# A change to a kernel

A Trainium2 kernel in Tile. Each change is traced through the code before it is run; then its result is given, and at the end why.

## The inputs

From the reference program:

~~~python
D_MODEL = 1024
BATCH = 1
SEQ = 512
DEPTH = 1
HEAD_DIM = 64
D_MIX = D_MODEL
D_MIX_A = D_MIX // 2
D_MIX_B = D_MIX - D_MIX_A
N_HEADS_A = D_MIX_A // HEAD_DIM
DIFF_QK_DIM = HEAD_DIM // 2
N_HEADS_B = D_MIX_B // HEAD_DIM
GQA_GROUP = 4
N_KV_B = N_HEADS_B // GQA_GROUP
D_FF = ((8 * D_MODEL // 3 + 127) // 128) * 128
GRID_W = 64
ROPE_THETA = 10000.0
ROPE_AXIS_DIM = HEAD_DIM // 2
N_BUCKETS = 32
MAX_DISTANCE = 128
Q_BLOCK = 128
EPS = 1e-6
COLS_QA = N_HEADS_A * 2 * DIFF_QK_DIM
COLS_KA = N_HEADS_A * 2 * DIFF_QK_DIM
COLS_VA = N_HEADS_A * HEAD_DIM
COLS_QB = N_HEADS_B * HEAD_DIM
COLS_KB = N_KV_B * HEAD_DIM
COLS_VB = N_KV_B * HEAD_DIM
D_IN_PROJ = COLS_QA + COLS_KA + COLS_VA + COLS_QB + COLS_KB + COLS_VB
_first_inputs = first_inputs
_narrow_inputs = first_inputs
CTX_LEN = 256
RET_W = D_MODEL // 2
RET_HEADS = 4
RET_HEAD_DIM = RET_W // RET_HEADS
RET_CHUNK = 128
ROPE_BASE = 10000.0
ROPE_FREQS = RET_HEAD_DIM // 4
FNET_W = D_MODEL // 4
N_BRANCH = 3
def setup_inputs(seed=0):
    out = dict(first_inputs(seed))
    for name, value in second_inputs(seed + 1).items():
        if name != "x":
            out[name + "_2"] = value
    for name, value in third_inputs(seed + 2).items():
        if name != "x":
            out[name + "_3"] = value
    return out
def setup_inputs(seed=0):
    import zlib
    import numpy as np
    out = dict(_drawn_inputs(seed))
    spreads = {}
    factors = {'c_2': 8.0,
     'ctx_2': 8.0,
     'c_ctx_2': 8.0,
     'w_mod_2': 8.0,
     'b_mod_2': 8.0,
     'g_pre_mix_2': 8.0,
     'g_post_mix_2': 8.0,
     'g_pre_mlp_2': 8.0,
     'g_post_mlp_2': 8.0,
     'w_in_2': 8.0,
     'ret_decay_logit_2': 8.0,
     'sgu_w_s_2': 8.0,
     'sgu_b_s_2': 8.0,
     'sgu_norm_2': 8.0,
     'w_branch_a_2': 8.0,
     'w_branch_b_2': 8.0,
     'w_branch_c_2': 8.0,
     'w_out_2': 8.0,
     'w_up_2': 8.0,
     'w_down_2': 8.0,
     'norm_mix_3': 8.0,
     'short_conv_b_3': 64.0,
     'q_norm_3': 8.0,
     'kv_norm_3': 8.0,
     'qk_norm_q_3': 8.0,
     'qk_norm_k_3': 8.0,
     'filt_b3_3': 4.82,
     'hyena_bias_3': 8.0,
     'out_norm_attn_3': 35.385,
     'out_norm_hyena_3': 39.966,
     'norm_ffn_3': 3.982,
     'ffn_conv_b_3': 4.069,
     'w_ple_gate_3': 2.898,
     'ple_norm_3': 64.0}
    for name, (base, spread) in spreads.items():
        noise = np.random.default_rng([zlib.crc32(name.encode()), seed]).standard_normal(out[name].shape)
        drawn = base * np.exp(spread * noise) if base else spread * noise
        out[name] = __import__('jax').numpy.asarray(drawn.astype(out[name].dtype))
    for name, factor in factors.items():
        out[name] = (out[name] * factor).astype(out[name].dtype)
    return out
~~~

## The kernel

This version passes the check below. Parts that the changes do not touch are left out, as marked.

~~~python
import math
from contextlib import ExitStack, contextmanager
import numpy as np
import concourse.bass as bass
import concourse.tile as tile
from concourse import mybir
F32 = mybir.dt.float32
F32R = mybir.dt.float32r
I32 = mybir.dt.int32
AF = mybir.ActivationFunctionType
ALU = mybir.AluOpType
AX = mybir.AxisListType
PSUM = bass.MemoryType.PSUM
T = 512
EPS = 1e-6
LN2 = math.log(2.0)
def f32v(ap):
    return ap.bitcast(F32)
class K:
    NU = 8
    NL = 4
    NW = 3
    BANKS = {"mm": "abcdef", "scores": "ab", "turned": "cd", "out": "ef", "st": "g", "bg": "h", "abcd": "abcd", "ef": "ef"}
    def __init__(self, ctx, tc, D):
        self.tc, self.nc, self.D = tc, tc.nc, D
        self.turn = {}
        E = ctx.enter_context
        self.const = E(tc.tile_pool(name="const", bufs=1))
        self.wp = E(tc.tile_pool(name="wp", bufs=4))
        self.xp = E(tc.tile_pool(name="xp", bufs=1))
        self.tp = E(tc.tile_pool(name="tp", bufs=1))
        self.dr = E(tc.tile_pool(name="dr", bufs=1, space=bass.MemoryType.DRAM))
        self.ps = E(tc.tile_pool(name="ps", bufs=1, space=PSUM))
        nc = self.nc
        self.ident = self.const.tile([128, 128], F32, name="ident")
        nc.sync.dma_start(out=self.ident, in_=D["ident"])
        self.ones = self.const.tile([128, 128], F32, name="ones")
        nc.vector.memset(self.ones, 1.0)
        self.rs_bias = self.const.tile([128, 1], F32, name="rs_bias")
        nc.vector.memset(self.rs_bias, 0.5 * LN2 * (127 - 0.04304))
    def t(self, name, dt=F32):
        return self.tp.tile([128, 512], dt, name=name, tag="u", bufs=self.NU)
    def ld(self, name):
        return self.tp.tile([128, 512], F32, name=name, tag="ld", bufs=self.NL)
    def tx(self, name):
        return f32v(self.keep(name, 16, F32R, self.xp, tag="x"))
    def small(self, name, w, bufs=2):
        return self.tp.tile([128, w], F32, name=name, tag=name, bufs=bufs)
    def keep(self, name, bufs, dt=F32, pool=None, tag=None, w=512):
        return (pool or self.ph).tile([128, w], dt, name=name, tag=tag or name, bufs=bufs)
    @contextmanager
    def phase(self, name):
        old = getattr(self, "ph", None)
        with self.tc.tile_pool(name=name, bufs=1, reuse_waits="tile") as p:
            self.ph = p
            yield
        self.ph = old
    def psum(self, kind="mm"):
        ring = self.BANKS[kind]
        tag = ring[self.turn.get(kind, 0) % len(ring)]
        self.turn[kind] = self.turn.get(kind, 0) + 1
        return self.ps.tile([128, 512], F32, name=tag, tag=tag, bufs=1)
    def mm3(self, out, pairs):
        self.mm3x(out, pairs, True, True)
    def mm3x(self, out, pairs, first, last):
        n = len(pairs)
        for i, (ah, al, bh, bl) in enumerate(pairs):
            mm = self.nc.tensor.matmul
            mm(out, ah, bh, start=(first and i == 0), stop=False)
            mm(out, ah, bl, start=False, stop=False)
            mm(out, al, bh, start=False, stop=(last and i == n - 1))
    def weight(self, src, n, nk):
        nc = self.nc
        raw = self.wp.tile([128, 1024], F32, name="wraw", tag="wraw", bufs=self.NW)
        nc.sync.dma_start(out=raw[:, :n], in_=src)
        hi = self.wp.tile([128, 1024], F32R, name="whi", tag="whi", bufs=self.NW)
        nc.scalar.activation(hi[:, :n], raw[:, :n], AF.Copy)
        lo = self.wp.tile([128, 1024], F32R, name="wlo", tag="wlo", bufs=self.NW)
        nc.vector.tensor_sub(lo[:, :n], raw[:, :n], f32v(hi[:, :n]))
        w = n // nk
        return [(hi[:, k * w:(k + 1) * w], lo[:, k * w:(k + 1) * w]) for k in range(nk)]
    def weight_bg(self, src):
        nc = self.nc
        raw = self.ph.tile([128, 512], F32, name="bwr", tag="bwr", bufs=2)
        nc.sync.dma_start(out=raw, in_=src)
        hi = self.ph.tile([128, 512], F32R, name="bwh", tag="bwh", bufs=2)
        nc.scalar.activation(hi, raw, AF.Copy)
        lo = self.ph.tile([128, 512], F32R, name="bwl", tag="bwl", bufs=2)
        nc.gpsimd.tensor_sub(lo, raw, f32v(hi))
        return hi, lo
    def split_act(self, x, name, bufs, scale=None):
        nc = self.nc
        pool = self.xp if name == "x" else self.ph
        hi = self.keep(name + "h", bufs, F32R, pool, tag=name)
        lo = self.keep(name + "l", bufs, F32R, pool, tag=name)
        if scale is None:
            nc.scalar.activation(hi, x, AF.Copy)
            nc.vector.tensor_sub(lo, x, f32v(hi))
        else:
            nc.scalar.activation(hi, x, AF.Copy, scale=scale)
            nc.vector.scalar_tensor_tensor(out=lo, in0=x, scalar=scale, in1=f32v(hi), op0=ALU.mult, op1=ALU.subtract)
        return hi, lo
    def rsqrt(self, p, w, scale):
        nc = self.nc
        m, y, u, r = (self.tp.tile([128, 64], F32, name=n, tag="rs4" if n != "rr" else "rsr", bufs=4 if n != "rr" else 6) for n in ("rm", "ry", "ru", "rr"))
        m, y, u, r = (t[:, :w] for t in (m, y, u, r))
        nc.vector.tensor_scalar(out=m, in0=p, scalar1=scale, scalar2=EPS, op0=ALU.mult, op1=ALU.add)
        nc.scalar.activation(y, m.bitcast(I32), AF.Exp, scale=-0.5 * LN2 / 2 ** 23, bias=self.rs_bias)
        for c, o in ((1.50017, y), (1.5, r)):
            nc.vector.tensor_mul(u, y, y)
            nc.vector.scalar_tensor_tensor(out=u, in0=u, scalar=-0.5, in1=m, op0=ALU.mult, op1=ALU.mult)
            nc.vector.scalar_tensor_tensor(out=o, in0=u, scalar=c, in1=y, op0=ALU.add, op1=ALU.mult)
        return r
    def tok_sums(self, st, s, ind, n, nq=4):
        for q in range(nq):
            self.nc.tensor.matmul(st[:, q * n:q * n + n], s[:, q * 128:q * 128 + 128], ind[:, :n], start=True, stop=True)
    def rows(self, r, kind="mm"):
        p = self.psum(kind)
        for q in range(4):
            self.nc.tensor.transpose(p[:, q * 128:q * 128 + 128], r[:, q:q + 1].to_broadcast([128, 128]), self.ident)
        return p
    def head_rows(self, r, split, kind="mm"):
        nc = self.nc
        e = self.t("hr").rearrange("p (q w) -> p q w", q=4)
        n = r.shape[2]
        if split:
            for i in range(2):
                nc.gpsimd.tensor_copy(e[:, :, i * 64:i * 64 + 64].rearrange("p q (h d) -> p q h d", h=2), r.unsqueeze(3).to_broadcast([128, 4, 2, 32]))
        else:
            nc.gpsimd.tensor_copy(e.rearrange("p q (h d) -> p q h d", h=n), r.unsqueeze(3).to_broadcast([128, 4, n, 128 // n]))
        p = self.psum(kind)
        for q in range(4):
            nc.tensor.transpose(p[:, q * 128:q * 128 + 128], e[:, q], self.ident)
        return p
    def rstd(self, acc, dim=1024):
        st = self.psum("st")
        self.tok_sums(st, acc, self.ones, 1)
        return self.rsqrt(st[:, :4], 4, 1.0 / dim)
    def on_rows(self, r):
        rb = self.keep("rb", 2, pool=self.xp)
        self.nc.scalar.activation(rb, self.rows(r), AF.Copy)
        return rb
    def sumsq(self, sqs):
        acc = sqs[0]
        for s in sqs[1:]:
            acc = self.acc_sq(acc, s, False)
        return acc
    def feed_start(self, g):
        self.fg, self.facc, self.fx = g, None, []
        self.fres = self.dr.tile([8, 128, 512], F32, name="resid", tag="resid", bufs=2)
    def feeder(self, g):
        self.feed_start(g)
        return lambda c, x: self.feed(x)
    def feed(self, x):
        nc = self.nc
        c = len(self.fx)
        self.fx.append(self.split_act(x, "x", 16, self.fg[:, c:c + 1]))
        nc.sync.dma_start(out=self.fres[c], in_=x)
        self.facc = self.acc_sq(self.facc, self.sq(x), c >= 6)
    def feed_end(self):
        r = self.rstd(self.facc)
        return self.fx, (self.on_rows(r), r), self.fres
    def load_x(self, res, c):
        x = self.ld("xo")
        self.nc.sync.dma_start(out=x, in_=res[c])
        return x
    def sq(self, x):
        s = self.t("sq")
        self.nc.scalar.activation(s, x, AF.Square)
        return s
    def gains(self, key, n, pool=None):
        g = (pool or self.ph).tile([128, n], F32, name="g_" + key)
        self.nc.sync.dma_start(out=g, in_=self.D[key])
        return g
    def ffn_silu(self, inp, wg, wu, wd, on_chunk):
        nc = self.nc
        xhl, (rb, rtok), res = inp
        xs = []
        for c in range(8):
# ... lines 180 to 183 left out
        for gi, gn in enumerate((8, 7, 7)):
            hs = []
            for j in range(j0, j0 + gn):
                W = self.weight(self.D[wg][j], 1024, 8)
                pg = self.psum()
                self.mm3(pg, [W[k] + xhl[k] for k in range(8)])
                W = self.weight(self.D[wu][j], 1024, 8)
                pu = self.psum()
                self.mm3(pu, [W[k] + xhl[k] for k in range(8)])
                gt = self.t("gt")
                nc.vector.tensor_mul(gt, pg, rb)
                th = self.t("th")
                nc.scalar.activation(th, gt, AF.Tanh, scale=0.5)
                ut = self.t("ut")
                nc.vector.tensor_mul(ut, pu, rb)
                s = self.t("s")
                nc.vector.scalar_tensor_tensor(out=s, in0=th, scalar=1.0, in1=gt, op0=ALU.add, op1=ALU.mult)
# ... lines 201 to 203 left out
            for c in range(8):
                W = self.weight(self.D[wd][c][:, j0 * 128:(j0 + gn) * 128], gn * 128, gn)
# ... lines 206 to 214 left out
    def bias_rows(self):
        nc = self.nc
        tb = self.ph.tile([32, 8], F32, name="tb")
        nc.sync.dma_start(out=tb, in_=self.D["rel_bias"])
        d1 = self.dr.tile([8, 1024], F32, name="be1")
        d2 = self.dr.tile([128, 8, 1024], F32, name="be2")
        for i in range(2):
            oh = self.ld("oh")
            nc.sync.dma_start(out=oh[:32], in_=self.D["onehot"][:, i * 512:(i + 1) * 512])
            p = self.psum()
            nc.tensor.matmul(p[:8], tb, oh[:32], start=True, stop=True)
            e = self.t("be")
            nc.vector.tensor_scalar(out=e[:8], in0=p[:8], scalar1=-1.0, scalar2=None, op0=ALU.mult)
# ... lines 228 to 230 left out
    def neg_lam(self):
        nc = self.nc
        w = self.ph.tile([128, 4, 32], F32, name="lamv")
        for i, n in enumerate(("lambda_q1", "lambda_k1", "lambda_q2", "lambda_k2")):
            nc.sync.dma_start(out=w[:, i], in_=self.D[n].to_broadcast([128, 32]))
        pr = self.ph.tile([128, 2, 32], F32, name="lamp")
        nc.vector.tensor_mul(pr[:, 0], w[:, 0], w[:, 1])
        nc.vector.tensor_mul(pr[:, 1], w[:, 2], w[:, 3])
        s = self.ph.tile([128, 2], F32, name="lams")
        nc.vector.reduce_sum(s, pr, axis=AX.X)
        e = self.ph.tile([128, 2], F32, name="lame")
        nc.scalar.activation(e, s, AF.Exp)
        d = self.ph.tile([128, 1], F32, name="lamd")
        nc.vector.tensor_sub(d, e[:, 1:2], e[:, 0:1])
        r = self.ph.tile([128, 1], F32, name="lamr")
        nc.vector.tensor_scalar(out=r, in0=d, scalar1=-(0.8 - 0.6 * math.exp(-0.0)), scalar2=None, op0=ALU.add)
        return r
    def proj(self, src, xhl, nk=8, kind="mm"):
        W = self.weight(src, nk * 128, nk)
        p = self.psum(kind)
        self.mm3(p, [W[k] + xhl[k] for k in range(nk)])
        return p
    def attend(self, heads):
        nc = self.nc
        fin, pv = None, None
        for unit, vt, odd, dst, done in heads + [(None,) * 5]:
            ps_ = []
            for q in range(4):
# ... lines 259 to 261 left out
                fin = (f2, ps_) if unit else None
                if pv:
                    self.values(pv, q)
            if pv:
                self.fold(pv[0], pv[3], pv[4])
                if pv[5]:
                    pv[5]()
            pv = [None, ps_, vt, odd, dst, done] if unit else None
    def values(self, pv, kc):
        nc = self.nc
        if kc == 0:
            pv[0] = self.psum("out")
        o, ps_, vt = pv[:3]
        pt = self.psum("turned")
        for q in range(4):
            nc.tensor.transpose(pt[:, q * 128:(q + 1) * 128], ps_[q][:, kc * 128:(kc + 1) * 128], self.ident)
        hi = self.keep("pth", 4, F32R, tag="pt")
        lo = self.keep("ptl", 4, F32R, tag="pt")
        nc.scalar.activation(hi, pt, AF.Copy)
        nc.vector.tensor_sub(lo, pt, f32v(hi))
        nc.tensor.matmul(o, vt[kc], hi, start=(kc == 0), stop=False)
        nc.tensor.matmul(o, vt[kc], lo, start=False, stop=(kc == 3))
    def fold(self, o, odd, dst):
        nc = self.nc
        a, b = (slice(64, 128), slice(0, 64)) if odd else (slice(0, 64), slice(64, 128))
        c = self.t("fold")
        nc.scalar.activation(c[a], o[b], AF.Copy)
        nc.vector.tensor_add(dst[a], o[a], c[a])
    def soft(self, p, mx, sm, e=None):
        e = e or self.tx("e")
        self.nc.scalar.activation(e, p, AF.Exp, scale=-1.0, bias=mx, accum_out=sm)
        return e
    def parts(self, f, name, scale=None):
        nc = self.nc
        hl = self.keep("hl", 1, F32R, w=1024).rearrange("p (a w) -> p a w", a=2)
        if scale is None:
            nc.scalar.activation(hl[:, 0], f, AF.Copy)
            nc.vector.tensor_sub(hl[:, 1], f, f32v(hl[:, 0]))
        else:
            nc.scalar.activation(hl[:, 0], f, AF.Copy, scale=scale)
            nc.vector.scalar_tensor_tensor(out=hl[:, 1], in0=f, scalar=scale, in1=f32v(hl[:, 0]), op0=ALU.mult, op1=ALU.subtract)
        d = self.dr.tile([128, 2, 512], F32, name=name, tag=name, bufs=4)
        nc.sync.dma_start(out=d, in_=f32v(hl))
        return d
    def part_rows(self, d, part, row, dims):
        return bass.AP(tensor=d.tensor, offset=d.offset + row * 1024 + part * 512, ap=[[s * 1024, n] for s, n in dims] + [[1, 512]])
    def v_tokens(self, src, xhl, vt, rtok, nh):
        nc = self.nc
        for half in range(2):
            pv = [self.psum() for _ in range(4)]
            for k0, kn in ((0, 3), (3, 3), (6, 2)):
                W = self.weight(src[half][:, k0 * 320:(k0 + kn) * 320], kn * 320, kn)
                for q in range(4):
                    s = slice(q * 128, (q + 1) * 128)
                    self.mm3x(pv[q][:, :320], [(xhl[k0 + k][0][:, s], xhl[k0 + k][1][:, s]) + W[k] for k in range(kn)], k0 == 0, k0 == 6)
            for q in range(4):
                hv = vt[q][:, half * 5:half * 5 + 5]
                pvv = pv[q][:, :320].rearrange("p (h d) -> p h d", h=5)
                nc.scalar.activation(hv[:, :, 0:64], pvv, AF.Copy, scale=rtok[:, q:q + 1])
                nc.vector.scalar_tensor_tensor(out=hv[:, :, 64:128], in0=pvv, scalar=rtok[:, q:q + 1], in1=f32v(hv[:, :, 0:64]), op0=ALU.mult, op1=ALU.subtract)
    def mix1(self, inp, gnext, bg):
        nc, D = self.nc, self.D
        xhl, (rb, rtok), res = inp
        outer = self.ph
        gs0 = self.ph.tile([128, 1], F32, name="subln0")
        nc.sync.dma_start(out=gs0, in_=D["diff_subln"])
        gs = self.ph.tile([128, 1], F32, name="subln")
        nc.vector.tensor_scalar(out=gs, in0=gs0, scalar1=1.0 - (0.8 - 0.6 * math.exp(-0.0)), scalar2=None, op0=ALU.mult)
        gq = self.ph.tile([128, 2], F32, name="gqk")
        nc.sync.dma_start(out=gq, in_=D["qk_norm1"])
        ind = self.ph.tile([128, 4], F32, name="ind1")
        nc.sync.dma_start(out=ind, in_=D["ind1"])
        ocs = [self.keep("oc", 8) for _ in range(8)]
        with self.phase("att"):
            self.heads1(xhl, rb, rtok, gq, ind, ocs, bg)
        with self.phase("wo"):
            ohl = [None] * 8
# ... lines 339 to 341 left out
            for c in range(8):
                xo = self.load_x(res, c)
                p = self.proj(D["w_out"][c], ohl)
                xn = self.t("xn")
                nc.vector.tensor_add(xn, p, xo)
                self.feed(xn)
            return self.feed_end()
    def heads1(self, xhl, rb, rtok, gq, ind, ocs, bg):
        nc, D = self.nc, self.D
        nlam, brows = self.nlam, self.brows
        cs = self.keep("rope", 1, w=1024).rearrange("p (a w) -> p a w", a=2)
        nc.sync.dma_start(out=cs, in_=D["rope1"])
        qfd = self.dr.tile([4, 128, 512], F32, name="qfd")
        pr = self.psum("st")
        for c in (4, 0, 1, 2, 3):
            p = self.proj(D["w1_in"][8 + c], xhl)
            f = self.keep("fs", 2)
            nc.vector.tensor_mul(f, p, rb)
            self.tok_sums(pr[:, c * 8:c * 8 + 8], self.sq(f), ind, 2)
            if c == 4:
                fk = f
            else:
                nc.sync.dma_start(out=qfd[c], in_=f)
        rr = self.rsqrt(pr[:, :40], 40, 1.0 / 64).rearrange("p (c q h) -> p c q h", c=5, q=4)
        def rope(c, name):
            if c == 4:
                f0 = fk
            else:
                f0 = self.ld("qf")
                nc.sync.dma_start(out=f0, in_=qfd[c])
            p = self.head_rows(rr[:, c], True)
            i = int(c == 4)
            a = self.t("ra")
            nc.vector.scalar_tensor_tensor(out=a, in0=f0, scalar=gq[:, i:i + 1], in1=cs[:, 0], op0=ALU.mult, op1=ALU.mult)
            rot = self.t("rot")
            for x, y in ((slice(0, 64), slice(64, 128)), (slice(64, 128), slice(0, 64))):
                nc.scalar.activation(rot[x], f0[y], AF.Copy, scale=gq[y, i:i + 1])
            b = self.t("rb_")
            nc.gpsimd.tensor_mul(b, rot, cs[:, 1])
            s = self.t("rs_")
            nc.gpsimd.tensor_add(s, a, b)
            f = self.t("rf")
            nc.vector.scalar_tensor_tensor(out=f, in0=p, scalar=1.0 if c == 4 else -0.125, in1=s, op0=ALU.mult, op1=ALU.mult)
            return self.parts(f, name)
        d = rope(4, "kpd")
        kg = []
        for kv in range(2):
# ... lines 389 to 393 left out
                ds.append(t)
            kg.append(ds)
        vt = [self.keep("vt", 4, F32R, w=1280).rearrange("p (h d) -> p h d", h=10) for _ in range(4)]
        self.v_tokens(D["w1_v"], xhl, vt, rtok, 5)
        def scaled(tag, p, scale):
            f = self.t("af")
            nc.vector.scalar_tensor_tensor(out=f, in0=p, scalar=scale, in1=rb, op0=ALU.mult, op1=ALU.mult)
            return self.parts(f, tag)
        def operand(tag, d, r, order):
            t = self.keep(tag, 2, F32R, w=1024).rearrange("p (r w) -> p r w", r=2)
            for b, o in enumerate(order):
                nc.sync.dma_start(out=f32v(t[32 * b:32 * b + 32]), in_=self.part_rows(d, o, 64 * r, [(1, 32), (32, 2)]))
            return t
        def diff_head(h, sms, q2, k2):
            r = h % 2
            bt = self.keep("btab", 2, w=896)
            nc.sync.dma_start(out=bt, in_=bass.AP(tensor=brows.tensor, offset=brows.offset + 127 + 1024 * h, ap=[[8 * 1024 - 1, 128], [1, 896]]))
            def unit(q):
                mx = self.small("mx", 2, 4)
                es = []
                for s in range(2):
                    p = self.psum("scores")
                    nc.tensor.matmul(p, q2[:96, s, q * 128:(q + 1) * 128], k2[:96, s], start=True, stop=True)
                    e0 = self.tx("e0")
                    nc.vector.tensor_tensor_reduce(out=e0, in0=p, in1=bt[:, 384 - 128 * q:896 - 128 * q], scale=1.0, scalar=0.0, op0=ALU.add, op1=ALU.min, accum_out=mx[:, s:s + 1])
                    es.append(self.soft(e0, mx[:, s:s + 1], sms[:, s, q, r:r + 1], e0))
                def weights():
                    rs = self.small("rs", 1, 4)
                    nc.vector.reciprocal(rs, sms[:, 1, q, r:r + 1])
                    nc.vector.scalar_tensor_tensor(out=rs, in0=rs, scalar=nlam, in1=sms[:, 0, q, r:r + 1], op0=ALU.mult, op1=ALU.mult)
                    nc.vector.scalar_tensor_tensor(out=es[1], in0=es[1], scalar=rs, in1=es[0], op0=ALU.mult, op1=ALU.add)
                    return es[1]
                return weights
            return unit
        def gqa_head(r, sms, qt, kt):
            def unit(q):
                mx = self.small("mx", 2, 4)
                p = self.psum("scores")
                for i in range(2):
                    nc.tensor.matmul(p, qt[:, q * 128:(q + 1) * 128], kt[i], start=(i == 0), stop=(i == 1))
                nc.vector.tensor_reduce(out=mx[:, 0:1], in_=p, op=ALU.min, axis=AX.X)
                e = self.soft(p, mx[:, 0:1], sms[:, 0, q, r:r + 1])
                return lambda: e
            return unit
        qds, kds, qgd = {}, {}, {}
        def lazy(mk):
            box = []
            def unit(q):
                if not box:
                    box.append(mk())
                return box[0](q)
            return unit
        def proj_q(c):
            qds[c] = scaled("qdd", self.proj(D["w1_in"][c], xhl), -(32 ** -0.5))
        def proj_k(c):
            kds[c] = scaled("kdd", self.proj(D["w1_in"][4 + c], xhl), 1.0)
        def mk_diff(c, r):
            return diff_head(2 * c + r, sms[c], operand("qd", qds[c], r, (0, 0, 1)), operand("kd", kds[c], r, (0, 1, 0)))
        def mk_gqa(c, r):
            t = self.keep("qg", 2, F32R)
            for i in range(2):
                nc.sync.dma_start(out=f32v(t[64 * i:64 * i + 64]), in_=self.part_rows(qgd[c], i, 32 * r, [(64, 2), (1, 32)]))
            return gqa_head(r, sms[4 + c], t, kg[c // 2])
        sms = [self.ph.tile([128, 2 if c < 4 else 1, 4, 2], F32, name=f"sums{c}") for c in range(8)]
        def normed(c):
            def done():
                ri = self.small("ri", 8)
                nc.vector.reciprocal(ri, sms[c][:, 0].rearrange("p q h -> p (q h)"))
                if c < 4:
                    st = self.psum("st")
                    self.tok_sums(st, self.sq(ocs[c]), ind[:, 2:4], 2)
                    m = self.small("rim", 8)
                    nc.vector.tensor_mul(m, ri, ri)
                    nc.vector.scalar_tensor_tensor(out=m, in0=st[:, :8], scalar=1.0 / 64, in1=m, op0=ALU.mult, op1=ALU.mult)
                    r = self.rsqrt(m, 8, 1.0)
                    nc.vector.tensor_mul(ri, ri, r)
                nc.vector.tensor_mul(ocs[c], ocs[c], self.head_rows(ri.rearrange("p (q h) -> p q h", q=4), False, "st"))
            return done
        for c in range(4):
            proj_q(c)
            proj_k(c)
            qgd[c] = rope(c, "qpd")
        heads = []
        for c in range(4):
            for r in range(2):
                h = 2 * c + r
                heads.append((lazy(lambda c=c, r=r: mk_diff(c, r)), [v[:, h] for v in vt], r, ocs[c], normed(c) if r else None))
            for r in range(2):
                h = 2 * c + r
                heads.append((lazy(lambda c=c, r=r: mk_gqa(c, r)), [v[:, 8 + h // 4] for v in vt], r, ocs[4 + c], normed(4 + c) if r else None))
        self.attend(heads)
        bg()
    def tok_proj(self, src, lhs, nk, n, ntok, evac, kind="mm"):
        ps = [self.psum(kind) for _ in range(ntok)]
        kp = 1024 // n
        for k0 in range(0, nk, kp):
            kn = min(kp, nk - k0)
            W = self.weight(src[:, k0 * n:(k0 + kn) * n], kn * n, kn)
            for q in range(ntok):
                s = slice(q * 128, (q + 1) * 128)
                self.mm3x(ps[q][:, :n], [(lhs[k0 + k][0][:, s], lhs[k0 + k][1][:, s]) + W[k] for k in range(kn)], k0 == 0, k0 + kn == nk)
        for q in range(ntok):
            evac(q, ps[q])
    def modulation(self):
        nc, D = self.nc, self.D
        cc = self.ph.tile([128, 8, 2], F32, name="cc")
        nc.sync.dma_start(out=cc, in_=D["cc"])
        th = self.ph.tile([128, 8, 2], F32, name="cth")
        nc.scalar.activation(th, cc, AF.Tanh, scale=0.5)
        sc = self.ph.tile([128, 8, 2], F32, name="csc")
        nc.vector.scalar_tensor_tensor(out=sc, in0=th, scalar=1.0, in1=cc, op0=ALU.add, op1=ALU.mult)
        hl = self.ph.tile([128, 8, 4], F32R, name="mchl")
        nc.scalar.activation(hl[:, :, 0:2], sc, AF.Copy, scale=0.5)
        nc.vector.scalar_tensor_tensor(out=hl[:, :, 2:4], in0=sc, scalar=0.5, in1=f32v(hl[:, :, 0:2]), op0=ALU.mult, op1=ALU.subtract)
        bm = self.ph.tile([128, 48], F32, name="bmod")
        nc.sync.dma_start(out=bm, in_=D["b_mod"])
        s = self.ph.tile([128, 48, 4], F32, name="mods")
        for n in range(12):
            p = self.psum("bg")
            for k in range(8):
                wh, wl = self.weight_bg(D["w_mod"][n][:, k * 512:(k + 1) * 512])
# ... lines 515 to 517 left out
            nc.scalar.activation(r[:4], p[:4], AF.Copy)
            tp = self.psum("bg")
            for m in range(4):
                nc.tensor.transpose(tp[:, m * 4:m * 4 + 4], r[:4, m * 128:(m + 1) * 128], self.ident[:4, :4])
            nc.vector.tensor_copy(s[:, 4 * n:4 * n + 4], tp[:, :16].rearrange("p (m r) -> p m r", r=4))
        self.mod = self.const.tile([128, 48], F32, name="mod")
        nc.vector.tensor_add(self.mod, s[:, :, 0], s[:, :, 2])
        nc.vector.tensor_add(self.mod, self.mod, bm)
        self.modc = self.const.tile([128, 16], F32, name="modc")
# ... lines 527 to 529 left out
        def comb(name, gain, m, one):
            r = self.const.tile([128, 8], F32, name=name)
            if one:
                nc.vector.scalar_tensor_tensor(out=r, in0=m, scalar=1.0, in1=gain, op0=ALU.add, op1=ALU.mult)
            else:
                nc.vector.tensor_mul(r, m, gain)
            return r
        self.cg = comb("cg", g[0], self.modc[:, 8:16], True)
        self.gg1 = comb("gg1", g[0], self.mod[:, 8:16], True)
        self.gt1 = comb("gt1", g[1], self.mod[:, 16:24], False)
        self.gg2 = comb("gg2", g[2], self.mod[:, 32:40], True)
        self.gt2 = comb("gt2", g[3], self.mod[:, 40:48], False)
    def log_decay(self):
        nc = self.nc
        x = self.ph.tile([128, 8], F32, name="dl")
        nc.sync.dma_start(out=x, in_=self.D["decay"].to_broadcast([128, 8]))
        v = [self.ph.tile([128, 8], F32, name=f"dl{i}") for i in range(6)]
# ... lines 547 to 559 left out
        self.lg = self.const.tile([128, 8], F32, name="lg")
        nc.vector.tensor_add(self.lg, y, n)
        self.lg513 = self.const.tile([128, 8], F32, name="lg513")
        nc.vector.tensor_scalar(out=self.lg513, in0=self.lg, scalar1=513.0, scalar2=None, op0=ALU.mult)
        self.nlg = self.const.tile([128, 8], F32, name="nlg")
        nc.vector.tensor_scalar(out=self.nlg, in0=self.lg, scalar1=-1.0, scalar2=None, op0=ALU.mult)
    def ctx_states(self):
        nc, D = self.nc, self.D
        xs = []
        for i in range(4):
            x = self.keep("cx", 4)
            nc.sync.dma_start(out=x, in_=D["ctx"][i])
            xs.append(x)
        acc = self.sumsq([self.sq(x) for x in xs])
        a2 = self.t("cacc")
        nc.vector.tensor_add(a2[:, :256], acc[:, :256], acc[:, 256:])
        p = self.psum("st")
        self.tok_sums(p, a2, self.ones, 1, 2)
        r = self.rsqrt(p[:, :2], 2, 1.0 / 1024)
        p = self.psum()
        for q in range(2):
            nc.tensor.transpose(p[:, q * 128:q * 128 + 128], r[:, q:q + 1].to_broadcast([128, 128]), self.ident)
        rb = self.t("crb")
        nc.scalar.activation(rb[:, :256], p[:, :256], AF.Copy)
        hl = []
        for c in range(8):
            t = self.t("ct")
            nc.vector.scalar_tensor_tensor(out=t[:, :256], in0=xs[c // 2][:, c % 2 * 256:c % 2 * 256 + 256], scalar=self.cg[:, c:c + 1], in1=rb[:, :256], op0=ALU.mult, op1=ALU.mult)
            w = self.keep("chl", 8, F32R)
            nc.scalar.activation(w[:, :256], t[:, :256], AF.Identity, bias=self.modc[:, c:c + 1])
            nc.vector.scalar_tensor_tensor(out=w[:, 256:], in0=t[:, :256], scalar=self.modc[:, c:c + 1], in1=f32v(w[:, :256]), op0=ALU.add, op1=ALU.subtract)
            hl.append((w[:, :256], w[:, 256:]))
        ps = self.ph.tile([128, 2, 2], F32, name="cpos")
        nc.sync.dma_start(out=ps, in_=D["ctxpos"])
        dec = self.ph.tile([128, 2, 2, 4], F32, name="cdec")
# ... lines 595 to 602 left out
        def evac(nm):
            def f(q, p):
                t = kv[nm, q] = self.keep("ckv", 4)
                nc.scalar.activation(t, p, AF.Copy)
            return f
# ... lines 608 to 619 left out
    def norm_mod(self, xs, gg, sh, scale_b):
        nc = self.nc
        out = []
        for c in range(8):
            t = self.keep("nm", 3)
            nc.vector.scalar_tensor_tensor(out=t, in0=xs[c], scalar=gg[:, c:c + 1], in1=scale_b, op0=ALU.mult, op1=ALU.mult)
            hi = self.keep("xh", 16, F32R, self.xp, tag="x")
            lo = self.keep("xl", 16, F32R, self.xp, tag="x")
            nc.scalar.activation(hi, t, AF.Identity, bias=sh[:, c:c + 1])
            nc.vector.scalar_tensor_tensor(out=lo, in0=t, scalar=sh[:, c:c + 1], in1=f32v(hi), op0=ALU.add, op1=ALU.subtract)
            out.append((hi, lo))
        return out
    def acc_sq(self, acc, s, fast):
        if acc is None:
            return s
        a = self.t("acc")
        (self.nc.vector if fast else self.nc.gpsimd).tensor_add(a, acc, s)
        return a
    def to_block2(self, gf):
        nc = self.nc
        st = [None, None]
        def on_chunk(c, x):
            s = self.sq(x)
            s2 = self.t("sq")
            nc.scalar.activation(s2, x, AF.Square, scale=gf[:, c:c + 1])
            st[0] = self.acc_sq(st[0], s, c == 7)
            st[1] = self.acc_sq(st[1], s2, c == 7)
        def finish(xs):
# ... lines 648 to 654 left out
            R = self.rsqrt(m, 4, 1.0)
            nc.vector.tensor_mul(R, R, r1)
            R = self.on_rows(R)
            rb1 = self.on_rows(r1)
            gg = self.ph.tile([128, 8], F32, name="gfgg")
            nc.vector.tensor_mul(gg, gf, self.gg1)
            h = self.norm_mod(xs, gg, self.mod[:, 0:8], R)
            res = self.dr.tile([8, 128, 512], F32, name="resid", tag="resid", bufs=2)
# ... lines 663 to 669 left out
        nc, D = self.nc, self.D
# ... lines 671 to 673 left out
        fs = []
# ... lines 675 to 680 left out
        ab = []
# ... lines 682 to 696 left out
    def v_and_vs(self, xhl, vhl, vs):
        nc = self.nc
        def e0(q, p):
            nc.scalar.activation(vhl[q][0][:, 0:384], p[:, :384], AF.Copy)
            nc.vector.tensor_sub(vhl[q][1][:, 0:384], p[:, :384], f32v(vhl[q][0][:, 0:384]))
        def e1(q, p):
            nc.scalar.activation(vhl[q][0][:, 384:], p[:, :128], AF.Copy)
            nc.vector.tensor_sub(vhl[q][1][:, 384:], p[:, :128], f32v(vhl[q][0][:, 384:]))
            nc.scalar.activation(vs[:, q], p[:, 128:384], AF.Gelu_apprx_tanh)
        self.tok_proj(self.D["w2_v"][0], xhl, 8, 384, 4, e0)
        self.tok_proj(self.D["w2_v"][1], xhl, 8, 384, 4, e1)
    def sgu(self, xhl, vs, br):
        nc, D = self.nc, self.D
# ... lines 710 to 719 left out
        gn = self.ph.tile([128, 2], F32, name="sgun")
# ... lines 721 to 741 left out
    def retention(self, xhl, vhl, br):
        nc, D = self.nc, self.D
        cs = self.keep("rope2", 1, w=1024).rearrange("p (a w) -> p a w", a=2)
# ... lines 745 to 749 left out
        st = self.psum("st")
        ogd = self.dr.tile([4, 128, 512], F32, name="ogd")
        for h in range(4):
            def rope(p, name):
                rot = self.t(name + "r")
                nc.scalar.activation(rot[0:64], p[64:128], AF.Copy)
                nc.scalar.activation(rot[64:128], p[0:64], AF.Copy)
                a = self.t(name + "a")
                nc.vector.tensor_mul(a, p, cs[:, 0])
                b = self.t(name + "b")
                nc.gpsimd.tensor_mul(b, rot, cs[:, 1])
                f = self.t(name + "f")
                nc.gpsimd.tensor_add(f, a, b)
                return f
# ... lines 764 to 808 left out
        rr = self.rsqrt(st[:, :16], 16, 1.0 / 128)
# ... lines 810 to 818 left out
    def mixer2(self, xhl, res):
        nc, D = self.nc, self.D
# ... lines 821 to 830 left out
        with self.phase("mrg"):
            mg = []
            for c in range(8):
                W = self.weight(D["w2_br"][c], 1024, 8)
# ... lines 835 to 862 left out
            res1 = self.dr.tile([8, 128, 512], F32, name="resid1")
# ... lines 864 to 872 left out
    def bcast_rstd(self, acc, dim=1024):
        return self.on_rows(self.rstd(acc, dim))
    def add_post(self, y, g, r, res, c):
        xo = self.load_x(res, c)
        nc = self.nc
        if c in (2, 5):
            nc.scalar.activation(y, y, AF.Copy, scale=g)
            nc.gpsimd.tensor_mul(y, y, r)
            nc.gpsimd.tensor_add(y, y, xo)
        else:
            nc.vector.scalar_tensor_tensor(out=y, in0=y, scalar=g, in1=r, op0=ALU.mult, op1=ALU.mult)
            nc.vector.tensor_add(y, y, xo)
        return y
    def mlp2(self, xhl, res, gnext):
        nc, D = self.nc, self.D
# ... lines 888 to 912 left out
        return self.feed_end()
    def conv3(self, p, rb, cw, cb, j, own=0):
        nc = self.nc
        z = self.keep("cz", 2) if own else self.t("cz")
        nc.vector.tensor_mul(z, p, rb)
        o = self.keep("co", own) if own else self.t("co")
        nc.scalar.activation(o, z, AF.Identity, scale=cw[:, j, 1:2], bias=cb[:, j:j + 1])
        nc.vector.scalar_tensor_tensor(out=o[:, 1:], in0=z[:, :511], scalar=cw[:, j, 0:1], in1=o[:, 1:], op0=ALU.mult, op1=ALU.add)
        nc.vector.scalar_tensor_tensor(out=o[:, :511], in0=z[:, 1:], scalar=cw[:, j, 2:3], in1=o[:, :511], op0=ALU.mult, op1=ALU.add)
        return o
    def bu(self, name, bufs=3):
        return self.keep(name, bufs, tag="bu")
    def bl(self, name):
        return self.keep(name, 2, tag="bl")
    def const_pair(self, src, tags=("bwh", "bwl"), bufs=2, pool=None):
        hl = []
        for i in range(2):
            t = self.keep(tags[i], bufs, F32R, pool)
            self.nc.gpsimd.dma_start(out=t, in_=src[i].bitcast(F32R))
            hl.append(t)
        return hl
    def filters(self):
        nc, D = self.nc, self.D
        z = self.bl("fz")
        nc.sync.dma_start(out=z[:33], in_=D["filt_z"])
        w1 = self.ph.tile([33, 64], F32, name="fw1")
        nc.sync.dma_start(out=w1, in_=D["filt_w1"])
        w23 = self.ph.tile([64, 2, 64], F32, name="fw23")
        nc.sync.dma_start(out=w23, in_=D["filt_w23"])
        fb = self.ph.tile([64, 4], F32, name="ffb")
        nc.sync.dma_start(out=fb, in_=D["filt_b"])
        sc = self.ph.tile([128, 4], F32, name="fsc")
        nc.sync.dma_start(out=sc, in_=D["filt_scale"])
        alt = self.ph.tile([128, 4], F32R, name="falt")
# ... lines 947 to 982 left out
        kd = self.dr.tile([9, 128, 512], F32, name="kfreq")
        def freq(j, i, sd, alternate=False):
            p = self.psum("bg")
            if alternate:
                for q in range(4):
                    for w in range(2):
                        nc.tensor.matmul(p[0:1], alt[:, q:q + 1], sd[q][w], start=(q + w == 0), stop=(q + w == 4))
            else:
                M = self.const_pair(D["dft_f"][4 * j + i])
                self.mm3(p, [(M[0][:, q * 128:q * 128 + 128], M[1][:, q * 128:q * 128 + 128]) + sd[q] for q in range(4)])
            return p
# ... lines 994 to 1010 left out
    def mix3(self, inp, gnext, kd):
        nc, D = self.nc, self.D
        xhl, (rb, rtok), res = inp
        cw = self.ph.tile([128, 12, 3], F32, name="scw")
# ... lines 1015 to 1018 left out
        gqk = self.ph.tile([128, 2, 3], F32, name="gqk3")
        nc.sync.dma_start(out=gqk, in_=D["qk_norm_3"])
        ind = self.ph.tile([128, 10], F32, name="ind3")
# ... lines 1022 to 1024 left out
        x0d = self.dr.tile([4, 128, 512], F32, name="x0d")
        with self.phase("va3"):
            vt = [self.keep("vt3", 4, F32R, w=1024).rearrange("p (h d) -> p h d", h=8) for _ in range(4)]
            rqc = self.ph.tile([128, 2, 32], F32, name="rqc")
# ... lines 1029 to 1034 left out
        with self.phase("out3"):
# ... lines 1036 to 1048 left out
            return self.feed_end()
    def latents(self, inp, gcq, gckv, gqk, ind, vt, rqc, us, x0d, cw, cb):
        nc, D = self.nc, self.D
        xhl, (rb, rtok), res = inp
# ... lines 1053 to 1069 left out
        def rope3(x1, x2, g):
            def m(x, i, t):
                o = self.t("rp")
                nc.vector.scalar_tensor_tensor(out=o, in0=x, scalar=gqk[:, g, 1 + i:2 + i], in1=cs[:, t], op0=ALU.mult, op1=ALU.mult)
                return o
            a, b = m(x1, 0, 0), m(x2, 1, 1)
            nc.gpsimd.tensor_sub(a, a, b)
            c, d = m(x2, 1, 0), m(x1, 0, 1)
            nc.gpsimd.tensor_add(c, c, d)
            return a, c
        def head_rstd(p):
            t = self.small("hrs", 32)
            nc.vector.tensor_copy(t, p[:, 32:64])
            nc.vector.tensor_add(t, t, p[:, 64:96])
            v = t.rearrange("p (q c h) -> p q c h", q=4, c=4)
            nc.vector.tensor_add(v, v, p[:, 0:32].rearrange("p (c q h) -> p q c h", c=4, q=4))
            return self.rsqrt(t, 32, 1.0 / 96)
        def convs(c):
            def conv(j):
                return self.conv3(self.proj(D["w3_uh"][j], xhl, kind="ef"), rb, cw, cb, j, 3)
            x1, vh = conv(4 + c), conv(8 + c)
            nc.gpsimd.tensor_mul(us[c], x1, vh)
            nc.sync.dma_start(out=x0d[c], in_=conv(c))
        cs = self.keep("rope3", 1, w=1024).rearrange("p (a w) -> p a w", a=2)
        nc.sync.dma_start(out=cs, in_=D["rope3"])
        ckv, skt, skv = latent((6, 7), gckv, 256, "ckv")
        cq, _, sq_ = latent(range(6), gcq, 768, "cq")
# ... lines 1097 to 1103 left out
        def ev(q, p):
            pv = p.rearrange("p (h d) -> p h d", h=8)
            nc.scalar.activation(vt[q][:, :, 0:64], pv, AF.Copy, scale=skt[:, q:q + 1])
            nc.vector.scalar_tensor_tensor(out=vt[q][:, :, 64:128], in0=pv, scalar=skt[:, q:q + 1], in1=f32v(vt[q][:, :, 0:64]), op0=ALU.mult, op1=ALU.subtract)
# ... lines 1108 to 1150 left out
    def heads3(self, qp, kp, vt, rqc, ocs):
        nc = self.nc
        def operand(ds, h):
            t = self.keep("op3", 4, F32R, w=1024).rearrange("p (a w) -> p a w", a=2)
            for r0, n, d, row in ((0, 64, ds[h // 2], 64 * (h % 2)), (64, 16, ds[4], 16 * h), (80, 16, ds[5], 16 * h)):
                nc.sync.dma_start(out=f32v(t[r0:r0 + n]), in_=d[row:row + n])
            return t
# ... lines 1158 to 1176 left out
        for c in range(4):
            sms = self.ph.tile([128, 4, 2], F32, name=f"sums{c}")
            def done(c=c, sms=sms):
                ri = self.small("ri", 8)
                nc.vector.reciprocal(ri, sms.rearrange("p q h -> p (q h)"))
                nc.vector.tensor_mul(ocs[c], ocs[c], self.head_rows(ri.rearrange("p (q h) -> p q h", q=4), False, "st"))
                state[0] = self.acc_sq(state[0], self.sq(ocs[c]), True)
# ... lines 1184 to 1188 left out
    def long_conv(self, us, kd, x0d, gb):
        nc, D = self.nc, self.D
# ... lines 1191 to 1199 left out
        Y = [[], []]
        for i in range(4):
# ... lines 1202 to 1208 left out
            for j, muls in enumerate(((kc, ksn), (ksn, kc2))):
                M = self.const_pair(D["dft_f"][4 * j + i])
# ... lines 1211 to 1220 left out
        for q in range(4):
            p = self.psum("bg")
            for j in range(2):
                M = self.const_pair(D["dft_i"][2 * q + j])
# ... lines 1225 to 1246 left out
    def ple(self):
        nc, D = self.nc, self.D
# ... lines 1249 to 1255 left out
        for c in range(8):
            if c % 2 == 0:
                W = self.weight_bg(D["w3_ple"][c // 2])
# ... lines 1259 to 1271 left out
        st = self.psum("bg")
# ... lines 1273 to 1275 left out
        d = self.dr.tile([8, 128, 512], F32, name="pled")
# ... lines 1277 to 1281 left out
    def ffn_conv(self, inp):
        nc, D = self.nc, self.D
        xhl, (rb, rtok), res = inp
        cw = self.ph.tile([128, 44, 3], F32, name="fcw")
# ... lines 1286 to 1320 left out
        nc, D = self.nc, self.D
# ... lines 1322 to 1332 left out
def program(tc, outs, D, first=0, last=9):
    with ExitStack() as ctx:
# ... lines 1335 to 1337 left out
        def start(name):
            feed = k.feeder(g[name])
            for c in range(8):
                x = k.ld("x0")
                nc.sync.dma_start(out=x, in_=D["x"][c])
                feed(c, x)
            return k.feed_end()
        def side():
            with k.phase("ple"):
                ed = k.ple()
            with k.phase("flt"):
                kd = k.filters()
            return ed, kd
        def store_res(res):
            for c in range(8):
                nc.sync.dma_start(out=outs[0][c], in_=k.load_x(res, c))
        if first in (0, 1, 2, 5, 6):
            s = start(("ffn1_norm", "mix_norm", "ffn2_norm", 0, 0, "norm_mix_3", "norm_ffn")[first])
        if first <= 1:
            with k.phase("pre"):
                k.nlam = k.const.tile([128, 1], F32, name="nlam")
# ... lines 1359 to 1366 left out
        if first <= 1:
            with k.phase("m1"):
                def bg():
                    with k.phase("mod"):
                        k.modulation()
                        k.log_decay()
# ... lines 1373 to 1414 left out
def panels(w):
    Kd, N = w.shape
    return np.ascontiguousarray(w.reshape(Kd // 128, 128, N // 128, 128).transpose(2, 1, 0, 3).reshape(N // 128, 128, Kd))
def cols(v):
    return np.ascontiguousarray(v.reshape(-1, 128).T)
def parts(c, axis):
    def r(v):
        u = v.astype(np.float32).view(np.uint32).astype(np.uint64)
        return ((u + 0x7FF + (u >> 12 & 1)) >> 12 << 12).astype(np.uint32).view(np.float32)
    hi = r(c)
    return np.concatenate([hi, r(c - hi)], axis)
def shape_consts():
    C = {"ident": np.eye(128, dtype=np.float32)}
# ... lines 1428 to 1435 left out
    col = np.tile(np.arange(64), 8).astype(np.float32)
# ... lines 1437 to 1443 left out
    col = np.tile(np.arange(64, dtype=f32), 8)
# ... lines 1445 to 1462 left out
    ang = np.tile((t.astype(f32)[:, None] * inv[None, :]).T, (8, 1))
    C["rope3"] = np.ascontiguousarray(np.stack([np.cos(ang), np.sin(ang)], 1))
    C["ind3"] = np.concatenate([p[:, None] // 64 == np.arange(2), p[:, None] // 16 == np.arange(8)], 1).astype(f32)
    L = 512
# ... lines 1467 to 1488 left out
PAIRS = np.stack([[h * 64 + 2 * np.arange(32) + i for h in range(2)] for i in range(2)]).reshape(-1)
def moving(w, n):
    Kd, N = w.shape
    return np.ascontiguousarray(w.reshape(Kd // 128, 128, N // n, n).transpose(2, 1, 0, 3).reshape(N // n, 128, -1))
def layout(I):
    A = shape_consts()
# ... lines 1495 to 1506 left out
    A["diff_subln"] = np.tile(I["diff_subln"][0], 2).reshape(128, 1)
    A["qk_norm1"] = np.ascontiguousarray(np.stack([np.tile(I[n][0], 2)[PAIRS] for n in ("q_norm", "k_norm")], 1))
# ... lines 1509 to 1526 left out
    J = {n[:-2]: v for n, v in I.items() if n.endswith("_3")}
# ... lines 1528 to 1531 left out
    A["w3_pe"] = panels(np.concatenate([np.tile(w[:, 1024 + 16 * i:1040 + 16 * i], (1, 8)) for i in range(2)], 1))
# ... lines 1533 to 1540 left out
    A["qk_norm_3"] = np.ascontiguousarray(np.stack([np.stack([np.tile(g[:64], 2), np.tile(g[64:80], 8), np.tile(g[80:], 8)], -1) for g in (J["qk_norm_q"][0], J["qk_norm_k"][0])], 1))
# ... lines 1542 to 1555 left out
def kernel(**inputs):
    import concourse.bacc as bacc
    from concourse.bass_utils import run_bass_kernel_spmd
    arrays = layout({n: np.asarray(a) for n, a in inputs.items()})
    nc = bacc.Bacc("TRN2", target_bir_lowering=False, num_devices=1)
    D = {n: nc.dram_tensor(n, a.shape, mybir.dt.from_np(a.dtype), kind="ExternalInput").ap() for n, a in arrays.items()}
    out = nc.dram_tensor("out", (8, 128, T), F32, kind="ExternalOutput").ap()
    with tile.TileContext(nc, schedule_with_timeline_sim=True) as tc:
        program(tc, [out], D)
    r = run_bass_kernel_spmd(nc, [arrays], core_ids=[0])
    return np.ascontiguousarray(r.results[0]["out"].reshape(1024, T).T)[None]
~~~

## The check

Each version is built for the chip and then run in the instruction-level simulator with its race detector on. The run must end, and the outputs must be finite and agree with the reference within bounds. A version can fail by a data race, a semaphore race, a deadlock, NaN or inf, wrong values, a read of memory that it has not written, or a refusal by the build. The simulator fills memory that was never written with NaN and refuses most reads of bytes that still belong to an earlier tile. Tile gives a tile its slot at its first write; tiles of one tag take their slots in the order in which the code first writes them, while other ready work may be reordered; a deadlock over slots is found when the kernel is built.

## Change 1, to the kernel above

~~~diff
--- before.py
+++ after.py
@@ -18,9 +18,10 @@
     return ap.bitcast(F32)
 class K:
     NU = 8
+    out = "out"
     NL = 4
     NW = 3
-    BANKS = {"mm": "abcdef", "scores": "ab", "turned": "cd", "out": "ef", "st": "g", "bg": "h", "abcd": "abcd", "ef": "ef"}
+    BANKS = {"mm": "abcdef", "scores": "ab", "turned": "cd", "out": "e", "pj": "f", "cdef": "cdef", "st": "g", "bg": "h", "abcd": "abcd", "ef": "ef"}
     def __init__(self, ctx, tc, D):
         self.tc, self.nc, self.D = tc, tc.nc, D
         self.turn = {}
@@ -270,7 +271,7 @@
     def values(self, pv, kc):
         nc = self.nc
         if kc == 0:
-            pv[0] = self.psum("out")
+            pv[0] = self.psum(self.out)
         o, ps_, vt = pv[:3]
         pt = self.psum("turned")
         for q in range(4):
@@ -308,7 +309,7 @@
     def v_tokens(self, src, xhl, vt, rtok, nh):
         nc = self.nc
         for half in range(2):
-            pv = [self.psum() for _ in range(4)]
+            pv = [self.psum("cdef") for _ in range(4)]
             for k0, kn in ((0, 3), (3, 3), (6, 2)):
                 W = self.weight(src[half][:, k0 * 320:(k0 + kn) * 320], kn * 320, kn)
                 for q in range(4):
@@ -351,37 +352,23 @@
         nlam, brows = self.nlam, self.brows
         cs = self.keep("rope", 1, w=1024).rearrange("p (a w) -> p a w", a=2)
         nc.sync.dma_start(out=cs, in_=D["rope1"])
-        qfd = self.dr.tile([4, 128, 512], F32, name="qfd")
-        pr = self.psum("st")
-        for c in (4, 0, 1, 2, 3):
-            p = self.proj(D["w1_in"][8 + c], xhl)
-            f = self.keep("fs", 2)
-            nc.vector.tensor_mul(f, p, rb)
-            self.tok_sums(pr[:, c * 8:c * 8 + 8], self.sq(f), ind, 2)
-            if c == 4:
-                fk = f
-            else:
-                nc.sync.dma_start(out=qfd[c], in_=f)
-        rr = self.rsqrt(pr[:, :40], 40, 1.0 / 64).rearrange("p (c q h) -> p c q h", c=5, q=4)
         def rope(c, name):
-            if c == 4:
-                f0 = fk
-            else:
-                f0 = self.ld("qf")
-                nc.sync.dma_start(out=f0, in_=qfd[c])
-            p = self.head_rows(rr[:, c], True)
             i = int(c == 4)
+            f0 = self.t("rf0")
+            nc.vector.tensor_mul(f0, self.proj(D["w1_in"][8 + c], xhl, kind="pj"), rb)
+            st = self.psum("st")
+            self.tok_sums(st, self.sq(f0), ind, 2)
+            rr = self.rsqrt(st[:, :8], 8, 1.0 / 64)
             a = self.t("ra")
             nc.vector.scalar_tensor_tensor(out=a, in0=f0, scalar=gq[:, i:i + 1], in1=cs[:, 0], op0=ALU.mult, op1=ALU.mult)
             rot = self.t("rot")
             for x, y in ((slice(0, 64), slice(64, 128)), (slice(64, 128), slice(0, 64))):
                 nc.scalar.activation(rot[x], f0[y], AF.Copy, scale=gq[y, i:i + 1])
-            b = self.t("rb_")
-            nc.gpsimd.tensor_mul(b, rot, cs[:, 1])
-            s = self.t("rs_")
-            nc.gpsimd.tensor_add(s, a, b)
+            nc.gpsimd.tensor_mul(rot, rot, cs[:, 1])
+            nc.gpsimd.tensor_add(rot, a, rot)
+            p = self.head_rows(rr.rearrange("p (q h) -> p q h", q=4), True, "st")
             f = self.t("rf")
-            nc.vector.scalar_tensor_tensor(out=f, in0=p, scalar=1.0 if c == 4 else -0.125, in1=s, op0=ALU.mult, op1=ALU.mult)
+            nc.vector.scalar_tensor_tensor(out=f, in0=p, scalar=1.0 if c == 4 else -0.125, in1=rot, op0=ALU.mult, op1=ALU.mult)
             return self.parts(f, name)
         d = rope(4, "kpd")
         kg = []
@@ -394,7 +381,6 @@
                 ds.append(t)
             kg.append(ds)
         vt = [self.keep("vt", 4, F32R, w=1280).rearrange("p (h d) -> p h d", h=10) for _ in range(4)]
-        self.v_tokens(D["w1_v"], xhl, vt, rtok, 5)
         def scaled(tag, p, scale):
             f = self.t("af")
             nc.vector.scalar_tensor_tensor(out=f, in0=p, scalar=scale, in1=rb, op0=ALU.mult, op1=ALU.mult)
@@ -444,12 +430,20 @@
                 return box[0](q)
             return unit
         def proj_q(c):
-            qds[c] = scaled("qdd", self.proj(D["w1_in"][c], xhl), -(32 ** -0.5))
+            qds[c] = scaled("qdd", self.proj(D["w1_in"][c], xhl, kind="pj"), -(32 ** -0.5))
         def proj_k(c):
-            kds[c] = scaled("kdd", self.proj(D["w1_in"][4 + c], xhl), 1.0)
+            kds[c] = scaled("kdd", self.proj(D["w1_in"][4 + c], xhl, kind="pj"), 1.0)
+        def prep(c):
+            proj_q(c)
+            proj_k(c)
+            qgd[c] = rope(c, "qpd")
         def mk_diff(c, r):
+            if c == 0 and r == 1:
+                self.v_tokens(D["w1_v"], xhl, vt, rtok, 5)
             return diff_head(2 * c + r, sms[c], operand("qd", qds[c], r, (0, 0, 1)), operand("kd", kds[c], r, (0, 1, 0)))
         def mk_gqa(c, r):
+            if r == 0 and c < 3:
+                prep(c + 1)
             t = self.keep("qg", 2, F32R)
             for i in range(2):
                 nc.sync.dma_start(out=f32v(t[64 * i:64 * i + 64]), in_=self.part_rows(qgd[c], i, 32 * r, [(64, 2), (1, 32)]))
@@ -469,10 +463,7 @@
                     nc.vector.tensor_mul(ri, ri, r)
                 nc.vector.tensor_mul(ocs[c], ocs[c], self.head_rows(ri.rearrange("p (q h) -> p q h", q=4), False, "st"))
             return done
-        for c in range(4):
-            proj_q(c)
-            proj_k(c)
-            qgd[c] = rope(c, "qpd")
+        prep(0)
         heads = []
         for c in range(4):
             for r in range(2):
~~~

### Trace

1. The hunks in order.
 - Class: adds `out = "out"`. `BANKS["out"]` shrinks from "ef" to "e", and rings "pj" = f and "cdef" are new.
 - `values`: asks for `self.psum(self.out)`, bank e.
 - `v_tokens`: four accumulators from "cdef".
 - `heads1` head: the five-projection loop, DRAM tile `qfd`, tag `fs` and the shared [.., :40] statistics go. `rope` now projects on bank f, sums on g, and takes its rows on g. `b` and `s` fold into `rot` (tag "u").
 - `self.v_tokens(...)` moves from before the heads into `mk_diff(0, 1)`.
 - `proj_q` and `proj_k` use "pj". `prep(c)` bundles them with `rope`. `mk_gqa(c, 0)` calls `prep(c + 1)` for c < 3, and only `prep(0)` stays before `attend`.

2. Names. `self.out` resolves to the class string "out", and `BANKS["out"]` exists. Inside `heads1`, `self.v_tokens` and `xhl`, `rtok`, `vt` are in scope. `mk_diff` and `prep` are defined before use. Nothing fails here.

3. Shapes in the new `rope`. `tok_sums(st, ..., ind, 2)` writes columns q*2 to q*2+1 for q = 0..3, eight columns, token block first and head second. `rsqrt(st[:, :8], 8, 1/64)` returns [128, 8], and `"p (q h) -> p q h", q=4` gives [128, 4, 2]. `head_rows(..., True, "st")` broadcasts that, the same shape as the old `rr[:, c]`, to [128, 4, 2, 32]. The values match the old ones.

4. GpSimd operands in `rope`. `tensor_mul(rot, rot, cs[:, 1])` and `tensor_add(rot, a, rot)` read and write SBUF only, so GpSimd's lack of PSUM access is not touched. Both are in place on identical addresses. They are consecutive Pool instructions, but each partition stays with its own core, and Tile tracks the dependency besides. `p` is read by `nc.vector` with one PSUM input. Legal.

5. Bank g in `rope`. `st` is written by `tok_sums` and read by the first `tensor_scalar` of `rsqrt`. Then `head_rows` takes g again. The second tile needs only the release of the first, whose reader does not depend on the second. No cycle.

6. Bank e with one slot. Is a second `o` opened before `fold` has read the first? `pv[0]` is taken at kc = 0, and `self.fold(pv[0], ...)` follows kc = 3 in the same trip, before the next head's kc = 0. One live tile at a time, so one bank suffices.

7. `v_tokens` on c, d, e, f. It is called through `lazy` at head 1, q = 0, inside the unit. Values of head 0 need `pv`, which is set only after head 0's trip, and `values(pv, 0)` reads `vt`. Some of `attend`'s lines for the unit call are left out; the printed `self.values(pv, q)` ends the q body and the unit's closure is already in `fin = (f2, ps_)` before it. So the writers of `vt` are recorded before the first reader, and no "turned" or "out" tile is open. Closed on those lines.

8. `rtok` (tag "rsr", six slots) now lives until head 1. Between its write and `v_tokens`, `rope(4)` and `rope(0)` take one slot each and release it. At most three are occupied; no shortage.

9. Other operands with a longer life are `rb` and `xhl`. `rb` has tag "rb" with two slots, and no printed `on_rows` call falls inside `attend`. `xhl` is built by `self.split_act(x, "x", 16, ...)`: `hi` and `lo` for each of eight chunks, all with `tag=name`, "x", in pool `xp`, `bufs=16`. That is 8 × 2 = 16 tiles in 16 slots: the tag is full while `xhl` is alive.

10. Who else writes tag "x" inside the heads? `tx` is `self.keep(name, 16, F32R, self.xp, tag="x")`. `unit(q)` of a diff head does `e0 = self.tx("e0")`, and the GQA unit reaches `self.tx("e")` through `soft`. Before the change, every reader of `xhl` in `heads1` (the loop projections, `v_tokens`, all `proj_q`/`proj_k`) was recorded ahead of `self.attend(heads)`, so the 16 slots could free up for the scores.

11. Now run it. `prep(0)` reads `xhl`. Head 0, unit 0, s = 0: the matmul writes bank a, and `tensor_tensor_reduce(out=e0, ...)` is the first write of a 17th tile of tag "x". It needs one of the 16 to be released. Each of the 16 is read again by `v_tokens` (head 1), `prep(1)` (head 2), `prep(2)` (head 6) and `prep(3)` (head 10), because `proj` walks k = 0..7 over both parts. A release depends on all accessors, so no slot is free before `prep(3)`'s projections have run.

12. Could the scheduler simply run those projections early, since other ready work may be reordered? `v_tokens` perhaps: its banks c, d, e, f come before any `values` tile in tag order, and its weights need no score. `prep(1)`: `proj_q(1)` can fill bank f, but `scaled` then writes `f = self.t("af")`, tag "u". Head 0's `fold` tile, `c = self.t("fold")`, is also tag "u" and is recorded at the end of head 1's trip, ahead of `prep(1)` at head 2. First writes of one tag keep code order, so "af" waits for "fold".

13. "fold" reads `o` of head 0, produced by `values` from `ps_`, which holds `es[1]`, made of `e0` tiles. So "af" waits for `e0`. Bank f stays occupied by `proj_q(1)`, `proj_k(1)` cannot start, and `prep(2)` and `prep(3)` behind it on bank f cannot either. The circle: `e0` → release of an `xhl` tile → `prep(3)` matmul → bank f from `proj_q(1)` → "af" → "fold" → `values` → `e0`.

14. Does an unseen line open a slot? The left-out lines of `heads1` only sit between `kg = []` and `kg.append(ds)`, and `mix1` hands `xhl` on unchanged. The sixteen tiles are what `proj` reads. A missing line cannot free a tile that printed code reads later.

15. Remaining places. `qdd`, `kdd` and `qpd` DRAM tags have `bufs=4` for four uses each. SBUF shrinks by tag `fs`. Phases end as before.

16. Weighing. The riskless-looking parts (single bank e, in-place `rot`, late `vt`) hold. The slot cycle over tag "x" is independent of timing and is met at the first score of head 0, so the build should find no schedule and report a deadlock.

Verdict before the run: it deadlocks (chance of passing: 4 in 100).

### Result

The version deadlocked.

~~~text
DeadlockException: Deadlock detected!
Tile xo_6659 (needed by I-6660, InstDMACopy from kernel.py::166) is waiting for a slot of tag 'ld' of pool 'tp' (bufs=4); all of that tag's slots are held by xo_6485, xo_6527, xo_6571, xo_6615.
Tile btab_3834 (needed by I-3835, InstDMACopy from kernel.py::396) is waiting for a slot of tag 'btab' (without tag= or offset=, a tile's tag is its name) of pool 'att' (bufs=2); all of that tag's slots are held by btab_3053, btab_3371.
Tile a_3067 (needed by I-3068, InstMatmult from kernel.py::402) is waiting for a slot of tag 'a' (without tag= or offset=, a tile's tag is its name) of pool 'ps' (bufs=1); all of that tag's slots are held by a_3056.
Tile b_3072 (needed by I-3073, InstMatmult from kernel.py::402) is waiting for a slot of tag 'b' (without tag= or offset=, a tile's tag is its name) of pool 'ps' (bufs=1); all of that tag's slots are held by b_3061.
Tile e0_3058 (needed by I-3059, InstCustomDveAnt from kernel.py::404) is waiting for a slot of tag 'x' of pool 'xp' (bufs=16); all of that tag's slots are held by xh_2468, xh_2505, xh_2544, xh_2583, xh_2622, xh_2661, xh_2700, xh_2739, xl_2469, xl_2506, xl_2545, xl_2584, xl_2623, xl_2662, xl_2701, xl_2740.
Tile f_3525 (needed by I-3526, InstMatmult from kernel.py::70) is waiting for a slot of tag 'f' (without tag= or offset=, a tile's tag is its name) of pool 'ps' (bufs=1); all of that tag's slots are held by f_3487.
Tile whi_4108 (needed by I-4109, InstActivation from kernel.py::78) is waiting for a slot of tag 'whi' (without tag= or offset=, a tile's tag is its name) of pool 'wp' (bufs=3); all of that tag's slots are held by whi_3521, whi_3560, whi_4070.
Tile wraw_4693 (needed by I-4694, InstDMACopy from kernel.py::76) is waiting for a slot of tag 'wraw' (without tag= or offset=, a tile's tag is its name) of pool 'wp' (bufs=3); all of that tag's slots are held by wraw_4106, wraw_4145, wraw_4655.
[cut]
~~~

## Trying a fix

Steps 11 to 13 found it: `e0_3058` waits for tag 'x', whose 16 slots `xh_2468` to `xl_2740` fill, while `f_3525` waits behind bank f's holder `f_3487`. Scores need slots outside 'x': four idle 'ld' slots, plus two replacing the dropped `fs`.

~~~diff
--- before.py
+++ after.py
@@ -401,5 +401,5 @@
                     p = self.psum("scores")
                     nc.tensor.matmul(p, q2[:96, s, q * 128:(q + 1) * 128], k2[:96, s], start=True, stop=True)
-                    e0 = self.tx("e0")
+                    e0 = (self.ld("e1") if s else self.keep("e0", 2))[:, :]
                     nc.vector.tensor_tensor_reduce(out=e0, in0=p, in1=bt[:, 384 - 128 * q:896 - 128 * q], scale=1.0, scalar=0.0, op0=ALU.add, op1=ALU.min, accum_out=mx[:, s:s + 1])
                     es.append(self.soft(e0, mx[:, s:s + 1], sms[:, s, q, r:r + 1], e0))
@@ -419,5 +419,5 @@
                     nc.tensor.matmul(p, qt[:, q * 128:(q + 1) * 128], kt[i], start=(i == 0), stop=(i == 1))
                 nc.vector.tensor_reduce(out=mx[:, 0:1], in_=p, op=ALU.min, axis=AX.X)
-                e = self.soft(p, mx[:, 0:1], sms[:, 0, q, r:r + 1])
+                e = self.soft(p, mx[:, 0:1], sms[:, 0, q, r:r + 1], self.ld("e")[:, :])
                 return lambda: e
             return unit
~~~

Scores no longer wait for `xhl`. A head keeps four tiles in 'ld', exactly its slots; the next head waits for the earlier head's `values`, which need nothing later. The short-lived half takes two slots of 2 KiB, the space `fs` gave back. The risk is that four slots leave no spare, or that a left-out line of `attend` holds a fifth tile; a fault behind the deadlock could also show. Passing is likely. Chance of passing: 80 in 100.

The patched version passed the check.

The run confirms that scores outside tag 'x' end the deadlock, and the check passed with the interleaving kept; the patched version was not run on a chip. "four idle 'ld' slots" is false: the message shows `xo` tiles from `load_x` holding all four. The patch cures the fault, but those loads now queue behind the scores, and a head's scores in 'ld' wait for the earlier head's `values`. `attend`'s left-out lines were guessed at.

## Why change 1 failed

The deciding rule has two halves. That tiles of one tag are first written in code order is among the check's stated rules. That a slot is released only after every accessor is how Tile makes its releases. Before the change, every printed reader of `xhl` in `heads1` preceded `self.attend(heads)`, and that order alone let `tx` share tag "x" with it.

On a chip. The build stops while the instructions are being ordered, so no program exists and nothing reaches a chip.

The trace in hindsight. Steps 9 to 13 decided it, and they hold. Recounted, heads 2, 6 and 10 are `mk_gqa(c, 0)` for c = 0, 1, 2.

Step 7 rested on the left-out unit call in `attend`. Single bank e, the in-place `rot`, the late `v_tokens` and the values of the new `rope` did not get to run in the failing version. They are all in the patched version, which passed as a whole; no run tested one of them alone. The trace named no second fault, and the run showed none.

To carry over. When readers of a long-lived operand are moved past the first write of another tile that shares its tag, count the operand's tiles, together with the new tiles that must be live before the moved readers run, against the tag's bufs. If they do not fit, follow whether the moved readers can run without the new tiles, through bank order and the order of other shared tags.
